# A change to a kernel

A Trainium2 kernel in raw Bass. Each change is traced through the code before it is run; then its result is given, and at the end why.

## The inputs

From the reference program:

~~~python
D_MODEL = 1024
BATCH = 1
SEQ = 1024
DEPTH = 1
DEC_BATCH = 8
DEC_SEQ = 4
PAST_LEN = 8192
PAGE_SIZE = 128
HGRN_KD = 128
HGRN_HEADS = D_MODEL // HGRN_KD
HGRN_VD = D_MODEL // HGRN_HEADS
HGRN_K = HGRN_HEADS * HGRN_KD
HGRN_V = HGRN_HEADS * HGRN_VD
CHUNK = 16
CONV_DIM = D_MODEL
CONV_WIDTH = 31
D_FF = -(-8 * D_MODEL // (3 * 256)) * 256
EPS = 1e-6
IN_SIZES = (HGRN_K, HGRN_K, HGRN_V, HGRN_V, CONV_DIM, CONV_DIM, D_MODEL, D_MODEL)
IN_COLS = sum(IN_SIZES)
IN_SPLITS = tuple(int(s) for s in np.cumsum(IN_SIZES)[:-1])
kernel_name = "hgrn2_conformer_gated_hybrid_step"
_drawn_inputs = setup_inputs
def setup_inputs(seed: int = 0) -> dict:
    key = jax.random.key(seed)
    ks = jax.random.split(key, 24)
    f32 = jnp.float32
    nrm = lambda k, shape, s: jax.random.normal(k, shape, f32) * s
    d = D_MODEL
    return {
        "x_prompt": nrm(ks[0], (BATCH, SEQ, d), 1.0),
        "x_sample": nrm(ks[1], (DEC_BATCH, DEC_SEQ, d), 1.0),
        "state_hgrn": nrm(ks[2], (DEPTH, DEC_BATCH, HGRN_HEADS, HGRN_KD, HGRN_VD), 0.5),
        "state_conv": nrm(ks[3], (DEPTH, DEC_BATCH, CONV_WIDTH - 1, CONV_DIM), 0.5),
        "c_prompt": nrm(ks[4], (BATCH, d), 1.0),
        "c_sample": nrm(ks[5], (DEC_BATCH, d), 1.0),
        "w_ada": nrm(ks[6], (DEPTH, d, 6 * d), 0.5 * d ** -0.5),
        "b_ada": nrm(ks[7], (DEPTH, 6 * d), 0.02),
        "norm_mix_w": 1.0 + nrm(ks[8], (DEPTH, d), 0.02),
        "w_in": nrm(ks[9], (DEPTH, d, IN_COLS), d ** -0.5),
        "b_in": nrm(ks[10], (DEPTH, IN_COLS), 0.02),
        "lb_logits": nrm(ks[11], (DEPTH + 1, HGRN_K), 1.0),
        "hgrn_norm_w": 1.0 + nrm(ks[12], (DEPTH, HGRN_V), 0.02),
        "conv_dw_w": nrm(ks[13], (DEPTH, CONV_WIDTH, CONV_DIM), CONV_WIDTH ** -0.5),
        "conv_dw_b": nrm(ks[14], (DEPTH, CONV_DIM), 0.02),
        "conv_ln_w": 1.0 + nrm(ks[15], (DEPTH, CONV_DIM), 0.02),
        "conv_ln_b": nrm(ks[16], (DEPTH, CONV_DIM), 0.02),
        "w_out": nrm(ks[17], (DEPTH, HGRN_V + CONV_DIM, d), (HGRN_V + CONV_DIM) ** -0.5),
        "norm_ffn_w": 1.0 + nrm(ks[18], (DEPTH, d), 0.02),
        "w_ffn_in": nrm(ks[19], (DEPTH, d, 2 * D_FF), d ** -0.5),
        "w_ffn_out": nrm(ks[20], (DEPTH, D_FF, d), D_FF ** -0.5),
        "norm_final_w": 1.0 + nrm(ks[21], (d,), 0.02),
    }
def setup_inputs(seed=0):
    import zlib
    import numpy as np
    out = dict(_drawn_inputs(seed))
    spreads = {}
    factors = {'norm_mix_w': 2.902,
     'hgrn_norm_w': 8.0,
     'conv_dw_b': 8.0,
     'conv_ln_w': 8.0,
     'conv_ln_b': 8.0,
     'norm_ffn_w': 8.0,
     'norm_final_w': 2.747}
    for name, (base, spread) in spreads.items():
        noise = np.random.default_rng([zlib.crc32(name.encode()), seed]).standard_normal(out[name].shape)
        drawn = base * np.exp(spread * noise) if base else spread * noise
        out[name] = __import__('jax').numpy.asarray(drawn.astype(out[name].dtype))
    for name, factor in factors.items():
        out[name] = (out[name] * factor).astype(out[name].dtype)
    return out
~~~

## The kernel

This version passes the check below. Parts that the changes do not touch are left out, as marked.

~~~python
from contextlib import ExitStack
import concourse.bass as bass
from concourse import mybir
F32, F32R, I32 = mybir.dt.float32, mybir.dt.float32r, mybir.dt.int32
ACT = mybir.ActivationFunctionType
ALU = mybir.AluOpType
ds = bass.ds
P = 128
D = 1024
NJ = D // P
TP = 1024
NS, LS = 8, 4
TS = NS * LS
T = TP + TS
G, GW = 3, T // 3
NC = TP // P
LV = 7
HB = P // 2
TAPS = 31
HIST = TAPS - 1
# ... lines 21 to 23 left out
NF = FF // P
NSEQ = 1 + NS
EPS = 1e-6
SQ, SF, SV, SOG, SA, SB, SGA, SGB = range(8)
ORDER = (SB, SA, SV, SQ, SF, SOG, SGA)
NT = len(ORDER)
SH1, SC1, G1, SH2, SC2, G2 = range(6)
NADA = 4
V_BIN, V_MIX, V_HN, V_DWB, V_LNW, V_LNB, V_FFN, V_FIN = 0, 64, 72, 80, 88, 96, 104, 112
NVA = 120
V_ADA, V_LB0, V_LB1 = NVA, NVA + 48, NVA + 56
NVB = 64
V_DW = NVA + NVB
NDW = TAPS * NJ
NVEC = V_DW + NDW
# ... lines 39 to 42 left out
SLOTS = 4
N_ADA1 = N_LV + 4
ADA_AT = {N_MISC: 0, N_ADA1: 1, N_SATT: 2, N_KTS: 3}
ADA_BACK = {N_ADA1: 0, N_SATT: 1, N_KTS: 2, N_OT2: 3}
ACT_FILLS = (N_VT0, N_VT1, N_KT0, N_KT1, N_O0, N_O1, N_OS)
# ... lines 48 to 54 stand in the diff
           ("rec", N_OS), ("lnr", 2)] + [("rec", n) for n in range(N_KVS0, NFILL)])
# ... lines 56 to 68 left out
TAIL_AT = {f: n for n, f in enumerate((0, 2, 4, 5, 7, 8, 10, 11))}
# ... lines 70 to 80 stand in the diff
M_FIRST = (6, 7, 12, 13, 4, 5, 14, 15, 10, 11, 8, 9, 0, 1, 2, 3)
# ... lines 82 to 84 left out
ROW_PARTS = ((0, 512), (512, 512), (1024, TS))
class Idx:
    def __init__(self, n, i=None, per=0):
        assert per % 2 == 0
        self.n, self.i, self.per = n, i, per
    def __add__(self, m):
        return Idx(self.n + m, self.i, self.per)
    @property
    def v(self):
        return self.n if self.i is None else self.i * self.per + self.n
    @property
    def half(self):
        return self.n // 2 if self.i is None else self.i * (self.per // 2) + self.n // 2
    @property
    def par(self):
        return self.n % 2
def wait(eng, sem, value):
    if isinstance(value, int) and value <= 0:
        return
    eng.wait_ge(sem, value)
# ... lines 105 to 126 left out
        self.eng, self.chain, self.n, self.last, self.met = eng, chain, 0, None, met
    def do(self, ins):
        ins.then_inc(self.chain, 1)
        self.n += 1
        self.last = (self.chain, self.n)
    def tell(self, ins, sem, value):
        ins.then_inc(sem, 1)
        self.last = (sem, value)
    def settle(self):
        if self.last:
            self.eng.wait_ge(*self.last)
# ... lines 138 to 144 left out
        self.n, self.last = 0, None
def program(nc, x_prompt, x_sample, state_hgrn, state_conv, c_prompt, c_sample, w_ada, b_ada, norm_mix_w, w_in, b_in,
# ... lines 147 to 149 left out
    win_v, wada_v, wout_v, wfi_v, wfo_v = (
        w[0].rearrange("(k p) n -> p k n", p=P) for w in (w_in, w_ada, w_out, w_ffn_in, w_ffn_out))
    merged = nc.dram_tensor("merged_scratch", (2 * NJ, P, T), F32, kind="Internal").ap()
    xt_dram = nc.dram_tensor("xt_scratch", (NJ, P, T), F32, kind="Internal").ap()
    hist_dram = nc.dram_tensor("hist_scratch", (NJ, P, NS * HIST), F32, kind="Internal").ap()
    def at(name, shape, dt, offset):
        return nc.alloc_sbuf_tensor_at(name, shape, dt, offset=offset)
# ... lines 157 to 168 left out
    EIGHT = NJ * T * 4
    A1 = 16512
    A2, B1, C1, C2, WR = (A1 + n * EIGHT for n in range(1, 6))
    DD, END = WR + 6 * 4096, nc.sbuf_usable_end
    LOW = (nc.sbuf_base + 31) // 32 * 32
# ... lines 174 to 179 stand in the diff
    h2_hi, h2_lo = at("h2_hi", [P, NJ, T], F32R, A1), at("h2_lo", [P, NJ, T], F32R, A2)
    act_hi, act_lo = at("act_hi", [P, NF, GW], F32R, B1), at("act_lo", [P, NF, GW], F32R, B1 + NF * GW * 4)
    ystage = at("ystage", [P, D], F32, B1 + (2 * NF + 1) * GW * 4)
    w_raw = [at(f"w_raw{i}", [P, 8, P], F32, WR + i * 4096) for i in range(2)]
    w_hi = [at(f"w_hi{i}", [P, 8, P], F32R, WR + (2 + i) * 4096) for i in range(2)]
    w_lo = [at(f"w_lo{i}", [P, 8, P], F32R, WR + (4 + i) * 4096) for i in range(2)]
    d = Place(DD, END)
    ta, tb = d("ta", [P, T]), d("tb", [P, T])
    tab = (ta, tb)
    ysum = d("ysum", [P, T])
    vec = d("vec", [P, NVEC])
    mod = d("mod", [P, 6 * NJ, NSEQ])
    low_place = Place(LOW, A1)
    ct = low_place("ct", [P, NJ, P // 4])
    fold = low_place("fold", [P, NSEQ])
    ident, ones = d("ident", [P, P]), d("ones", [P, 1])
    am = d("am", [P, NJ, NSEQ])
    lbs = d("lbs", [P, 4, NJ])
    ms9, rs9 = d("ms9", [P, NC + 1]), d("rs9", [P, NC + 1])
# ... lines 199 to 221 left out
    eps = low_place("eps", [P, 1])
    mhalf = low_place("mhalf", [P, NC + 1])
    h2buf = low_place("h2buf", [P, GW])
    vblk = at("vblk", [2 * TS, NS // 2, P], F32, r.where["ktok"])
    mbuf = [at(f"mbuf{i}", [P, GW], F32, low_place.where["otok"] + i * GW * 4) for i in range(MBUF)]
# ... lines 227 to 240 stand in the diff
        return ctx.enter_context(nc.semaphore(name))
    def two(name):
        return [sem(f"{name}{i}") for i in range(2)]
    w_loaded = two("w_loaded")
    w_hi_ready, w_split = sem("w_hi_ready"), sem("w_split")
    block_done = sem("block_done")
    z_free = two("z_free")
    fill_done, fill_evac = sem("fill_done"), two("fill_evac")
# ... lines 249 to 258 left out
    vchain, gchain = sem("vchain"), sem("gchain")
# ... lines 260 to 270 stand in the diff
    centred, ln_squared, ln_added, ln_recip = sem("centred"), sem("ln_squared"), sem("ln_added"), sem("ln_recip")
# ... lines 272 to 275 left out
    xr_loaded = [sem(f"xr_loaded{i}") for i in range(2 * G)]
# ... lines 277 to 282 left out
    def zfree(tile):
        return z_free[tile.par], tile.half + 1
# ... lines 285 to 298 left out
    def seqs(ap):
        return ap.rearrange("p (s t) -> p s t", t=LS)
    def per_seq(ap):
        return ap.unsqueeze(2).to_broadcast([P, NS, LS])
# ... lines 303 to 307 left out
            T // 2 + T // 4 + 224, T // 2 + T // 4 + 240)
# ... lines 309 to 316 stand in the diff
        return slice(g * GW, (g + 1) * GW)
# ... lines 318 to 325 left out
    with ctx:
        block = ctx.enter_context(nc.Block())
        @block.sync
        def _(sp):
            def load_block(b, src, n=8):
                wait_apart(sp, met, w_split, b.v if b.i is None and b.n < 2 else (b + (-1)).v)
                sp.dma_start(w_raw[b.par][:, 0:n, :], src).then_inc(w_loaded[b.par], 16)
            sp.dma_start(crow[0:1, :], c_prompt).then_inc(c_loaded, 16)
            sp.dma_start(crow[1:NSEQ, :], c_sample).then_inc(c_loaded, 16)
# ... lines 335 to 351 stand in the diff
                           (V_LNW, conv_ln_w), (V_LNB, conv_ln_b), (V_FFN, norm_ffn_w)):
                rows(row, 0, w[0].rearrange("(r c) -> r c", c=P))
            rows(V_FIN, 0, norm_final_w.rearrange("(r c) -> r c", c=P))
            rows(0, 1, b_ada[0].rearrange("(r c) -> r c", c=P))
            rows(V_LB0 - NVA, 1, lb_logits.rearrange("l (r c) -> (l r) c", c=P))
# ... lines 357 to 384 stand in the diff
                wait_apart(sp, met, *evac(fill))
                sp.dma_start(cv_prompt[0, 0, :, ds(hh.v * P, P)], urow[0:HIST, :]).then_inc(u_stored, 16)
# ... lines 387 to 396 left out
            def load_s0(hh):
                wait(sp, s0_stored, hh.v * 16)
# ... lines 399 to 410 left out
            def recurrence_io(j, hh, f, before, f_before):
# ... lines 412 to 415 left out
                if hh is not None:
# ... lines 417 to 426 left out
                    if j == 6:
# ... lines 428 to 436 stand in the diff
                        if not rec:
# ... lines 438 to 443 left out
            def load_m(c):
                g, m = divmod(c, M2)
                if g:
                    wait(sp, m_split, c - MBUF + 1)
# ... lines 448 to 524 left out
            def store_y(g, c):
                c0, m = CHUNKS[c]
                sp.wait_ge(*evac(Idx(R_Y + R_Y_GRP * g + 2 * c + 3)))
                t0 = g * GW + c0
# ... lines 529 to 551 left out
            sp.wait_ge(y_staged, 16 * (G - 1) * len(CHUNKS))
# ... lines 553 to 558 left out
        @block.tensor
# ... lines 560 to 624 stand in the diff
                for kt in range(n):
                    if before_row is not None:
# ... lines 627 to 631 left out
                    if kt == n - 1:
                        last.then_inc(block_done, 1)
                    for s in range(slots.count(kt)):
# ... lines 635 to 649 stand in the diff
                return transpose(out, in_, ident[0:m, 0:m])
# ... lines 651 to 664 left out
            def rec_fill(n, hh, fill, of):
                def ready(m):
                    pe.wait_ge(operands_ready, hh.v * NREADY + m)
                def read(m):
# ... lines 669 to 741 left out
                elif n == N_KVS0:
                    ready(R_VBLK)
                    both = bank, small(fill + 1)
                    mm(both[0][:, :], ktok_s[0:TS, :], vblk[0:TS, :, :], start=True, stop=True).then_inc(fill_done, 1)
# ... lines 746 to 758 left out
            def token_sums(bank, row, n):
                for c in range(0, n, P):
                    m = min(P, n - c)
# ... lines 762 to 776 stand in the diff
                n = at[0] - (at[0] > LAST_PAUSE)
                at[0] += 1
# ... lines 779 to 786 left out
                if kind == "mu":
                    if m == 0:
                        pe.wait_ge(ysum_ready, NJ)
                    t0, w = ROW_PARTS[m]
# ... lines 791 to 835 left out
            for g in range(G):
# ... lines 837 to 854 left out
                def hidden(kk):
                    return lambda kt: pe.wait_ge(a_ready, NF * g + 8 * kk + kt + 1)
                with pe.Fori(0, NJ // 2) as i:
                    for n in range(2):
                        t = Idx(T_FFN + T_GRP * g + NF + n, i, 2)
                        pe.wait_ge(*zfree(t + (-2)))
# ... lines 861 to 868 left out
        def _(dve):
            V = nc.vector
            st = Steps(dve, vchain, met)
# ... lines 872 to 952 stand in the diff
                dve.wait_ge(w_hi_ready, b.v + 1)
                st.tell(V.tensor_tensor(w_lo[b.par][:, 0:n, :], w_raw[b.par][:, 0:n, :],
                                        w_hi[b.par][:, 0:n, :].bitcast(F32), ALU.subtract), w_split, b.v + 1)
# ... lines 956 to 1110 left out
            def tile_read(j, h, t0):
                t = t0 + j
                kind = ORDER[j]
                if kind == SA:
                    dve.wait_ge(*zfree(t + (-1)))
                    dve.wait_ge(block_done, t.v + 1)
# ... lines 1117 to 1125 left out
                elif kind == SF:
                    dve.wait_ge(*zfree(t))
                    st.do(V.tensor_scalar(f[:, :], ta[:, :], lbcol(1, h.v), lbcol(0, h.v), ALU.mult, ALU.add))
                    st.tell(V.tensor_scalar(k[:, :], ta[:, :], lbcol(2, h.v), lbcol(1, h.v), ALU.mult, ALU.add),
                            fk_ready, h.v + 1)
# ... lines 1131 to 1138 stand in the diff
                        slot = SLOTS * j + s
                        n = fill_in_slot(slot)
                        if n == 0 and rec and h.i is None:
# ... lines 1142 to 1150 stand in the diff
            heads(dve, body, st.restart)
# ... lines 1152 to 1161 left out
            def scale(n):
# ... lines 1163 to 1295 left out
            for g in range(G):
# ... lines 1297 to 1334 left out
                def ffn_out(n, i, last_pass):
# ... lines 1336 to 1352 left out
                    count = j.v + NJ * g + 1
# ... lines 1354 to 1373 left out
        def _(act):
            A = nc.scalar.activation
            def hi(b, n=8):
                act.wait_ge(*loaded(b))
                if not (b.i is None and b.n < 2):
                    act.wait_ge(block_done, (b + (-1)).v)
                A(w_hi[b.par][:, 0:n, :], w_raw[b.par][:, 0:n, :], ACT.Copy).then_inc(w_hi_ready, 1)
            def root(parts, ready):
                for n, (m, cols) in enumerate(parts):
                    last = A(rs9[0:m, cols], ms9[0:m, cols], ACT.Sqrt)
                last.then_inc(ready, 1)
# ... lines 1385 to 1410 stand in the diff
                z, bias = z3(t.par), column(V_BIN + kind * NJ, h.v)
                if kind == SB:
                    wait(act, gate_ready, h.v)
                    A(g3(tb[:, :]), z, ACT.Sigmoid, bias=bias).then_inc(zfree(t)[0], 1)
                elif kind == SV:
                    if before is not None:
                        act.wait_ge(fill_done, (before + N_MISC).v + 1)
                    A(g3(v[:, :]), z, ACT.Identity, bias=bias).then_inc(zfree(t)[0], 1)
                elif kind == SQ:
                    act.wait_ge(u_ready, h.v + 1)
                    A(g3(tb[:, :]), z, ACT.Sigmoid, bias=bias).then_inc(sig_ready, 1)
                elif kind == SF:
                    act.wait_ge(samples_done, h.v + 1)
                    A(g3(ta[:, :]), z, ACT.Sigmoid, bias=bias).then_inc(zfree(t)[0], 1)
                elif kind == SOG:
                    act.wait_ge(*zfree(t + (-2)))
# ... lines 1427 to 1435 left out
            def fill_read(n, hh, fill):
                bank = R[fill.par]
                left, count = evac(fill)
                act.wait_ge(fill_done, fill.v + 1)
                if n in (N_VT0, N_VT1, N_KT0, N_KT1):
                    out, c = (vtok, 4 * (n - N_VT0)) if n < N_LV else (ktok, 4 * (n - N_KT0))
                    A(out[:, c:c + 4, :], bank[:, :].rearrange("p (c n) -> p c n", c=4), ACT.Copy).then_inc(left, 1)
                    return
                out, c, m = (otok_s, 0, 2) if n == N_OS else (otok, 4 * (n - N_O0), 4)
                col = 4 * (n - N_O0)
# ... lines 1446 to 1448 left out
                A(out[:, c:c + m, :], bank[:, 0:m * P].rearrange("p (c n) -> p c n", c=m), ACT.Copy).then_inc(left, 1)
                if n == N_OS:
                    act.wait_ge(o_squared, 3 * hh.v + 3)
                    A(ors[:, :], oss[:, :], ACT.Sqrt, bias=eps[:, :], scale=1.0 / P).then_inc(o_root, 1)
            def scale(hh):
                act.wait_ge(o_recip, hh.v + 1)
                for c in range(NC + 2):
                    own = otok[:, c, :] if c < NC else otok_s[:, c - NC, :]
                    last = A(own, own, ACT.Identity, scale=ors[:, c:c + 1])
# ... lines 1458 to 1464 stand in the diff
                        tile_read(SGA, h + (-1), t0 + (-1), None)
# ... lines 1466 to 1476 left out
            def gate_b(n):
                t = Idx(ZT + n)
                act.wait_ge(block_done, t.n + 1)
# ... lines 1480 to 1605 left out
        def _(pool):
            Q = nc.gpsimd
            st = Steps(pool, gchain, met)
            def low(b):
                pool.wait_ge(w_hi_ready, b.v + 1)
                st.tell(Q.tensor_tensor(w_lo[b.par][:, :, :], w_raw[b.par][:, :, :], w_hi[b.par][:, :, :].bitcast(F32),
                                        ALU.subtract), w_split, b.v + 1)
# ... lines 1613 to 1616 left out
            st.do(Q.memset(ident[:, :], 0.0))
# ... lines 1618 to 1633 stand in the diff
                    st.do(Q.memset(buf, 0.0))
                st.do(Q.memset(S[0:2 * TS, LVB, 0:2 * NS], 1.0))
# ... lines 1636 to 1728 left out
            def root(g):
                pool.wait_ge(*evac(Idx(R_X2 + 2 * g)))
                m = GW - 2 * P
                st.do(Q.tensor_tensor(rs9[:, 0:2], ms9[:, 0:2], mhalf[:, 0:2], ALU.pow))
                st.tell(Q.tensor_tensor(rs9[0:m, 2:3], ms9[0:m, 2:3], mhalf[0:m, 2:3], ALU.pow), x2_recip, g + 1)
# ... lines 1734 to 1776 left out
~~~

## The check

Each version is built for the chip and then run in the instruction-level simulator with its race detector on. The run must end, and the outputs must be finite and agree with the reference within bounds. A version can fail by a data race, a semaphore race, a deadlock, NaN or inf, wrong values, a read of memory that it has not written, or a refusal by the build. The simulator fills memory that was never written with NaN and refuses most reads of bytes that still belong to an earlier tile.

## Change 1, to the kernel above

~~~diff
--- before.py
+++ after.py
@@ -48,7 +48,7 @@
 ADA_COL, BACK_COL = 384, 368
 NREADY = LV + 2
 R_START, R_LEVEL, R_VBLK = 1, 2, LV + 2
-CONV_SLOT = 8
+CONV_SLOT, CONV_SLOT0, TAP_SLOT0 = 8, 14, 12
 REC7 = NFILL * (NJ - 1)
 LAST = ([("rec", n) for n in range(N_LV)] + [("mu", n) for n in range(3)] + [("rec", n) for n in range(N_LV, N_KV0)]
         + [("lnss", 0), ("rec", N_KV0), ("rec", N_KV1), ("lnr", 0), ("rec", N_O0), ("rec", N_O1), ("lnr", 1),
@@ -70,11 +70,10 @@
 STORE_AT = (7, 10, 13)
 PEELED = 14
 CHUNKS = tuple((c * P, min(P, GW - c * P)) for c in range((GW + P - 1) // P))
-P0_C, P0_VEC, P0_X = 0, 1, 2
-P0_HIST = P0_X + 2 * (NC + 1)
-P0_ADA = P0_HIST + 4
-P0_ROWS = P0_ADA + 1
-N0 = P0_ROWS + 3
+N_TURNS = 2 * (NC + 1)
+XN = 8
+WADA = 3
+HIST_SLOT = 2 * SLOTS
 XBUF = 4
 M2 = 2 * NJ
 MBUF = 7
@@ -174,6 +173,7 @@
     h_hi, h_lo = at("h_hi", [P, NJ, T], F32R, A1), at("h_lo", [P, NJ, T], F32R, A2)
     xt = at("xt", [P, NJ, T], F32, B1)
     yb = at("yb", [P, NJ, T], F32, B1)
+    xn, xh = at("xn", [P, XN, D], F32, A1), at("xh", [P, NJ, T], F32, A2)
     m_lo = [at("m_lo_a", [P, NJ, T], F32R, A1), at("m_lo_b", [P, NJ, T], F32R, A2)]
     m_hi = [at("m_hi_a", [P, NJ, T], F32R, C1), at("m_hi_b", [P, NJ, T], F32R, B1)]
     x2 = at("x2", [P, NJ, T], F32, C2)
@@ -227,14 +227,14 @@
     assert MBUF * GW * 4 <= (2 * NC + 4) * P * 4
     murow = at("murow", [P, T], F32, r.where["up"])
     e = Place(C1, WR)
-    ada_w = [e(f"ada_w{i}", [P, 8, 2 * P]) for i in range(2)]
+    crow = e("crow", [NSEQ, D])
+    hrow = e("hrow", [NS // 2 * HIST, 2, D])
+    csig = e("csig", [NSEQ, D])
+    ht = e("ht", [P, NJ, NS * HIST])
+    ada_w = [e(f"ada_w{i}", [P, 2, 8, P]) for i in range(WADA)]
     xrow = [e(f"xrow{i}", [P, D]) for i in range(XBUF)]
-    hrow = e("hrow", [NS // 2 * HIST, 2, D])
-    ht = e("ht", [P, NJ, NS * HIST])
-    crow, csig = e("crow", [NSEQ, D]), e("csig", [NSEQ, D])
     vrow = e("vrow", [P, 4, P])
-    xsq = e("xsq", [P, T])
-    hbuf = (ta, tb, xsq)
+    hbuf = (ta, tb, ysum)
     Z = [ctx.enter_context(nc.psum_tensor(f"Z{i}", [P, G, 512], F32)) for i in range(2)]
     R = [ctx.enter_context(nc.psum_tensor(f"R{i}", [P, 512], F32)) for i in range(2)]
     def sem(name):
@@ -260,11 +260,15 @@
     rows_loaded, c_loaded, hrow_loaded, hist_copied = (
         sem("rows_loaded"), sem("c_loaded"), sem("hrow_loaded"), sem("hist_copied"))
     x_loaded = [sem(f"x_loaded{i}") for i in range(XBUF)]
-    adaw_loaded, adaw_used, adaw_read = two("adaw_loaded"), sem("adaw_used"), sem("adaw_read")
+    adaw_loaded = [sem(f"adaw_loaded{i}") for i in range(WADA)]
+    ada_done, mod_read, am_ready = sem("ada_done"), sem("mod_read"), sem("am_ready")
+    x_turned, x_evac, xn_scaled, xn_turned, xn_evac = (
+        sem("x_turned"), sem("x_evac"), sem("xn_scaled"), sem("xn_turned"), sem("xn_evac"))
+    hist_turned, hist_evac = sem("hist_turned"), sem("hist_evac")
     csig_ready, c_ready, x_squared = (
         sem("csig_ready"), sem("c_ready"), sem("x_squared"))
     p0_done, p0_evac = sem("p0_done"), sem("p0_evac")
-    ms_ready, rms_root, rms_ready = sem("ms_ready"), sem("rms_root"), sem("rms_ready")
+    rms_ready = sem("rms_ready")
     lb_in, lb_exp = sem("lb_in"), sem("lb_exp")
     h_full, h_hi_ready, h_ready = sem("h_full"), sem("h_hi_ready"), sem("h_ready")
     xt_stored, ht_stored = sem("xt_stored"), sem("ht_stored")
@@ -309,8 +313,13 @@
     def totals(l):
         n = (T, T // 2, T // 4, 128, 64, 32, 16, 8)[l]
         return f[:, 0:T] if l == 0 else tot[:, T_AT[l]:T_AT[l] + n]
-    def p0_bank(n):
-        return Z[n // 3 % 2][:, n % 3, :]
+    def tokens(t):
+        return P if t < NC else TS
+    def turn_bank(normed, n):
+        return Z[normed][:, n % 3, :]
+    def turned(tensor, n):
+        t, hf = divmod(n, 2)
+        return tensor[:, 4 * hf:4 * hf + 4, t * P:t * P + tokens(t)]
     def rec7(n):
         return Idx(REC7 + LAST_AT[("rec", n)])
     def group(g):
@@ -335,17 +344,19 @@
             def load_x(t):
                 if t >= XBUF:
                     sp.wait_ge(x_squared, t - XBUF + 1)
-                    sp.wait_ge(p0_done, P0_X + 2 * (t - XBUF + 1))
+                    sp.wait_ge(xn_scaled, t - XBUF + 1)
+                    sp.wait_ge(x_turned, 2 * (t - XBUF + 1))
                 n = P if t < NC else TS
                 src = x_prompt[0, t * P:(t + 1) * P, :] if t < NC else x_sample.rearrange("s t d -> (s t) d")
                 sp.dma_start(xrow[t % XBUF][0:n, :], src).then_inc(x_loaded[t % XBUF], 16)
-            def load_ada_cols(n):
-                if n >= 2:
-                    sp.wait_ge(adaw_used, n - 1)
-                sp.dma_start(ada_w[n % 2][:, :, :], wada_v[:, :, n * 2 * P:(n + 1) * 2 * P]) \
-                    .then_inc(adaw_loaded[n % 2], 16)
-            load_x(0)
-            load_x(1)
+            def load_mod(j):
+                if j >= WADA:
+                    sp.wait_ge(ada_done, j - WADA + 1)
+                for sec in (SH1, SC1):
+                    sp.dma_start(ada_w[j % WADA][:, sec, :, :], wada_v[:, :, sec * D + j * P:sec * D + (j + 1) * P]) \
+                        .then_inc(adaw_loaded[j % WADA], 16)
+            for t in range(XBUF):
+                load_x(t)
             def rows(row, tile, src):
                 sp.dma_start(vrow[row:row + src.shape[0], tile, :], src).then_inc(rows_loaded, 16)
             for row, w in ((V_BIN, b_in), (V_MIX, norm_mix_w), (V_HN, hgrn_norm_w), (V_DWB, conv_dw_b),
@@ -357,28 +368,22 @@
             taps = conv_dw_w[0].rearrange("t (r c) -> (t r) c", c=P)
             for n in range(2):
                 rows(0, 2 + n, taps[n * NDW // 2:(n + 1) * NDW // 2, :])
-            load_ada_cols(0)
-            load_x(2)
-            load_ada_cols(1)
-            load_x(3)
+            load_mod(0)
+            for t in range(XBUF, NC + 1):
+                load_x(t)
+            load_mod(1)
+            for b in range(2):
+                load_block(Idx(b), win_v[:, :, ORDER[b] * D:ORDER[b] * D + P])
+            for j in range(2, NJ):
+                load_mod(j)
             old = state_conv[0].rearrange("(two s) w d -> two (s w) d", two=2)
             for m in range(2):
                 sp.dma_start(hrow[:, m, :], old[m]).then_inc(hrow_loaded, 16)
-            for n in range(2, 8):
-                load_ada_cols(n)
-                if n + 2 <= NC:
-                    load_x(n + 2)
-            for b in range(2):
-                load_block(Idx(b), win_v[:, :, ORDER[b] * D:ORDER[b] * D + P])
+            sp.wait_ge(x_evac, N_TURNS)
+            sp.dma_start(xt_dram.rearrange("j p t -> p j t"), xt[:, :, :]).then_inc(xt_stored, 16)
             sp.dma_start(cv_sample[0, :, 0:HIST - LS, :], state_conv[0, :, LS:HIST, :]).then_inc(hist_copied, 16)
-            sp.wait_ge(p0_evac, P0_ROWS)
-            sp.dma_start(hist_dram.rearrange("j p w -> p j w"), ht[:, :, :]).then_inc(ht_stored, 16)
-            sp.dma_start(xt_dram.rearrange("j p t -> p j t"), xt[:, :, :]).then_inc(xt_stored, 16)
-            sp.wait_ge(ht_stored, 16)
-            sp.wait_ge(xt_stored, 16)
-            sp.wait_ge(x_squared, NC + 1)
+            sp.wait_ge(ada_done, NJ)
             sp.wait_ge(h_ready, NJ)
-            sp.wait_ge(adaw_used, 8)
             def load_ada(hh, p):
                 sp.dma_start(aw[:, :, :], wada_v[:, :, ds(hh.v * P + (G1 + p) * D, P)]).then_inc(ada_loaded, 16)
             def store_urow(hh, fill):
@@ -428,9 +433,13 @@
                         store_state(hh, f + N_KV1)
             def body(h, t0, f, rec):
                 for j in range(NT):
-                    load_block(t0 + j, win_v[:, :, ds(h.v * P + ORDER[j] * D, P)]) if not (
-                        h.i is None and h.n == 0 and j < 2) else None
-                    if j == 1:
+                    first = h.i is None and h.n == 0
+                    load_block(t0 + j, win_v[:, :, ds(h.v * P + ORDER[j] * D, P)]) if not (first and j < 2) else None
+                    if j == (2 if first else 1):
+                        if first:
+                            sp.wait_ge(hist_evac, 4)
+                            sp.dma_start(hist_dram.rearrange("j p w -> p j w"), ht[:, :, :]).then_inc(ht_stored, 16)
+                            sp.wait_ge(ht_stored, 16)
                         wait(sp, conv_done, h.v)
                         sp.dma_start(us[:, :, 0:HIST], hist_dram[ds(h.v, 1), :, :].rearrange(
                             "o p (s w) -> (o p) s w", w=HIST)).then_inc(hist_loaded, 16)
@@ -560,65 +569,78 @@
         def _(pe):
             mm, transpose = nc.tensor.matmul, nc.tensor.transpose
             pe.wait_ge(const_ready, 2)
-            def fill0(n):
-                if n >= 6:
-                    pe.wait_ge(p0_evac, n - 5)
-                return p0_bank(n)
             pe.wait_ge(c_ready, 1)
-            bank = fill0(P0_C)
             for j in range(NJ):
-                last = transpose(bank[:, j * NSEQ:(j + 1) * NSEQ], crow[:, j * P:(j + 1) * P], ident[0:NSEQ, 0:NSEQ])
+                last = transpose(R[0][:, j * NSEQ:(j + 1) * NSEQ], crow[:, j * P:(j + 1) * P], ident[0:NSEQ, 0:NSEQ])
             last.then_inc(p0_done, 1)
-            pe.wait_ge(rows_loaded, 16 * 12)
-            bank, col = fill0(P0_VEC), 0
-            for tile, n in enumerate((NVA, NVB, NDW // 2, NDW // 2)):
-                last = transpose(bank[:, col:col + n], vrow[0:n, tile, :], ident[0:n, 0:n])
-                col += n
-            last.then_inc(p0_done, 1)
-            def ada_cols(n):
-                pe.wait_ge(adaw_loaded[n % 2], 16 * (n // 2 + 1))
-                if n >= 2:
-                    pe.wait_ge(adaw_read, n - 1)
-                for kt in range(NJ):
-                    last = mm(R[n % 2][0:NSEQ, 0:2 * P], ct[:, kt, 0:NSEQ], ada_w[n % 2][:, kt, :],
-                              start=kt == 0, stop=kt == NJ - 1)
-                last.then_inc(adaw_used, 1)
-            pe.wait_ge(p0_evac, P0_C + 1)
+            def vectors():
+                pe.wait_ge(rows_loaded, 16 * 12)
+                col = 0
+                for tile, n in enumerate((NVA, NVB, NDW // 2, NDW // 2)):
+                    last = transpose(R[1][:, col:col + n], vrow[0:n, tile, :], ident[0:n, 0:n])
+                    col += n
+                last.then_inc(p0_done, 1)
+            def turn(t, row, normed, done, read):
+                m = tokens(t)
+                for n in range(2 * t, 2 * t + 2):
+                    wait(pe, read, n - 2)
+                    bank = turn_bank(normed, n)
+                    for j in range(4):
+                        last = transpose(bank[:, j * m:(j + 1) * m], row[0:m, (4 * (n % 2) + j) * P:(4 * (n % 2) + j + 1) * P],
+                                         ident[0:m, 0:m])
+                    last.then_inc(done, 1)
+            def turn_normed(t):
+                pe.wait_ge(xn_scaled, t + 1)
+                turn(t, xn[:, t % XN, :], 1, xn_turned, xn_evac)
             for t in range(NC + 1):
                 pe.wait_ge(x_loaded[t % XBUF], 16 * (t // XBUF + 1))
-                m = P if t < NC else TS
-                for hf in range(2):
-                    bank = fill0(P0_X + 2 * t + hf)
-                    for j in range(4):
-                        last = transpose(bank[:, j * m:(j + 1) * m],
-                                         xrow[t % XBUF][0:m, (4 * hf + j) * P:(4 * hf + j + 1) * P], ident[0:m, 0:m])
-                    last.then_inc(p0_done, 1)
-                if t < 8:
-                    ada_cols(t)
-            pe.wait_ge(hrow_loaded, 32)
-            m = NS // 2 * HIST
-            for n in range(4):
-                bank = fill0(P0_HIST + n)
+                turn(t, xrow[t % XBUF], 0, x_turned, x_evac)
+                if t:
+                    turn_normed(t - 1)
+                if t == 2:
+                    vectors()
+            turn_normed(NC)
+            def conditioning(j):
+                pe.wait_ge(adaw_loaded[j % WADA], 32 * (j // WADA + 1))
+                if j < 2:
+                    pe.wait_ge(p0_evac, 2)
+                wait(pe, mod_read, j - 1)
+                for sec in (SH1, SC1):
+                    for kt in range(NJ):
+                        last = mm(R[j % 2][:, sec * 16:sec * 16 + NSEQ], ada_w[j % WADA][:, sec, kt, :],
+                                  ct[:, kt, 0:NSEQ], start=kt == 0, stop=kt == NJ - 1)
+                last.then_inc(ada_done, 1)
+            def first_tiles():
+                pe.wait_ge(x_evac, N_TURNS)
+                pe.wait_ge(xn_evac, N_TURNS)
+                for j in range(2):
+                    conditioning(j)
+                for kt in range(NJ):
+                    if kt + 2 < NJ:
+                        conditioning(kt + 2)
+                    if kt == 0:
+                        pe.wait_ge(w_split, 2)
+                    pe.wait_ge(h_ready, kt + 1)
+                    for b in range(2):
+                        for m, (w, x) in enumerate(((w_hi[b], h_hi), (w_hi[b], h_lo), (w_lo[b], h_hi))):
+                            for g in range(G):
+                                last = mm(Z[b][:, g, 0:GW], w[:, kt, :], x[:, kt, g * GW:(g + 1) * GW],
+                                          start=kt == 0 and m == 0, stop=kt == NJ - 1 and m == 2)
+                        if kt == NJ - 1:
+                            last.then_inc(block_done, 1)
+            def hist_turn(n):
+                if n == 0:
+                    pe.wait_ge(hrow_loaded, 32)
+                    pe.wait_ge(mod_read, NJ)
+                wait(pe, hist_evac, n - 1)
+                m = NS // 2 * HIST
                 for j in range(2):
                     for row_tile in range(2):
                         c = (2 * j + row_tile) * m
-                        last = transpose(bank[:, c:c + m], hrow[:, row_tile, (2 * n + j) * P:(2 * n + j + 1) * P],
+                        last = transpose(R[n % 2][:, c:c + m], hrow[:, row_tile, (2 * n + j) * P:(2 * n + j + 1) * P],
                                          ident[0:m, 0:m])
-                last.then_inc(p0_done, 1)
-            bank = fill0(P0_ADA)
-            pe.wait_ge(adaw_read, 8)
-            for j in range(2 * NJ):
-                last = transpose(bank[:, j * NSEQ:(j + 1) * NSEQ],
-                                 tab[j // NJ][0:NSEQ, j % NJ * P:(j % NJ + 1) * P], ident[0:NSEQ, 0:NSEQ])
-            last.then_inc(p0_done, 1)
-            pe.wait_ge(rms_ready, 1)
-            for n, (t0, w) in enumerate(ROW_PARTS):
-                bank = fill0(P0_ROWS + n)
-                for c in range(0, w, P):
-                    m = min(P, w - c)
-                    last = mm(bank[:, c:c + m], rs9[0:m, (t0 + c) // P:(t0 + c) // P + 1].to_broadcast([m, P]),
-                              ident[0:m, 0:m], start=True, stop=True)
-                last.then_inc(p0_done, 1)
+                last.then_inc(hist_turned, 1)
+            first_tiles()
             def products(b, outs, n, hi, lo, first, last_block, at_slot=None, slots=(), before_row=None):
                 whi, wlo = w_hi[b.par], w_lo[b.par]
                 pe.wait_ge(w_split, b.v + 1)
@@ -635,15 +657,14 @@
                         at_slot()
             def z_tile(b, at_slot=None, slots=(), before_row=None):
                 t = b
-                if t.i is None and t.n < 2:
-                    pe.wait_ge(p0_evac, N0)
-                else:
-                    pe.wait_ge(*zfree(t + (-2)))
+                pe.wait_ge(*zfree(t + (-2)))
                 products(b, [Z[t.par][:, g, 0:GW] for g in range(G)], NJ,
                          lambda kt, g: h_hi[:, kt, g * GW:(g + 1) * GW], lambda kt, g: h_lo[:, kt, g * GW:(g + 1) * GW],
                          True, True, at_slot, slots, before_row)
             def small(fill):
-                if not (fill.i is None and fill.n < 2):
+                if fill.i is None and fill.n < 2:
+                    pe.wait_ge(hist_evac, 4)
+                else:
                     pe.wait_ge(*evac(fill + (-2)))
                 return R[fill.par]
             def tr(out, in_, m):
@@ -762,15 +783,17 @@
                     last = mm(bank[0:m, c // P:c // P + 1], row[:, c:c + m], ones[:, :], start=True, stop=True)
                 return last
             def body(h, t0, f, rec):
-                at = [0]
+                first = h.i is None and h.n == 0
+                at = [HIST_SLOT if first else 0]
                 def slot():
+                    if first and at[0] < HIST_SLOT + 4:
+                        hist_turn(at[0] - HIST_SLOT)
                     n = fill_in_slot(at[0])
                     if rec and n is not None:
                         rec_fill(n, h + (-1), f + n, lambda m: f + m)
                     at[0] += 1
-                for j in range(NT):
-                    first = h.i is None and h.n == 0 and j == 0
-                    z_tile(t0 + j, slot, (1, 3, 5, 7), (lambda kt: pe.wait_ge(h_ready, kt + 1)) if first else None)
+                for j in range(2 if first else 0, NT):
+                    z_tile(t0 + j, slot, (1, 3, 5, 7))
             heads(pe, body, lambda: None)
             at = [0]
             def last_slot():
@@ -872,81 +895,74 @@
             dve.wait_ge(c_loaded, 32)
             dve.wait_ge(csig_ready, 1)
             st.tell(V.tensor_tensor(crow[:, :], crow[:, :], csig[:, :], ALU.mult), c_ready, 1)
-            def evac0(n, out, in_):
+            def first_evac(n, out, in_):
                 dve.wait_ge(p0_done, n + 1)
                 st.tell(V.tensor_copy(out, in_), p0_evac, n + 1)
-            evac0(P0_C, ct[:, :, 0:NSEQ], p0_bank(P0_C)[:, 0:NJ * NSEQ].rearrange("p (j s) -> p j s", s=NSEQ))
-            evac0(P0_VEC, vec[:, :], p0_bank(P0_VEC)[:, 0:NVEC])
+            first_evac(0, ct[:, :, 0:NSEQ], R[0][:, 0:NJ * NSEQ].rearrange("p (j s) -> p j s", s=NSEQ))
             def scales(sec, w):
                 st.settle()
                 st.do(V.tensor_scalar(am[:, :, :], mod[:, sec * NJ:(sec + 1) * NJ, :], 1.0, None, ALU.add))
                 st.settle()
                 st.do(V.tensor_tensor(am[:, :, :], am[:, :, :], vec[:, w:w + NJ].unsqueeze(2).to_broadcast(
                     [P, NJ, NSEQ]), ALU.mult))
-            l0, l1 = vec[:, V_LB0:V_LB0 + NJ], vec[:, V_LB1:V_LB1 + NJ]
-            st.settle()
-            st.do(V.tensor_tensor(lbs[:, 3, :], l0, l1, ALU.max))
-            st.settle()
-            st.do(V.tensor_tensor(lbs[:, 0, :], l0, lbs[:, 3, :], ALU.subtract))
-            st.tell(V.tensor_tensor(lbs[:, 1, :], l1, lbs[:, 3, :], ALU.subtract), lb_in, 1)
+            def lower_bounds_in():
+                l0, l1 = vec[:, V_LB0:V_LB0 + NJ], vec[:, V_LB1:V_LB1 + NJ]
+                st.settle()
+                st.do(V.tensor_tensor(lbs[:, 3, :], l0, l1, ALU.max))
+                st.settle()
+                st.do(V.tensor_tensor(lbs[:, 0, :], l0, lbs[:, 3, :], ALU.subtract))
+                st.tell(V.tensor_tensor(lbs[:, 1, :], l1, lbs[:, 3, :], ALU.subtract), lb_in, 1)
+            def lower_bounds():
+                dve.wait_ge(lb_exp, 1)
+                st.do(V.tensor_tensor(lbs[:, 3, :], lbs[:, 0, :], lbs[:, 1, :], ALU.add))
+                st.settle()
+                st.do(V.reciprocal(lbs[:, 3, :], lbs[:, 3, :]))
+                st.settle()
+                st.do(V.tensor_tensor(lbs[:, 0, :], lbs[:, 0, :], lbs[:, 3, :], ALU.mult))
+                st.settle()
+                st.do(V.tensor_scalar(lbs[:, 1, :], lbs[:, 0, :], -1.0, 1.0, ALU.mult, ALU.add))
+                st.do(V.tensor_scalar(lbs[:, 2, :], lbs[:, 0, :], 1.0, None, ALU.subtract))
+            def normed_evac(t):
+                for n in range(2 * t, 2 * t + 2):
+                    dve.wait_ge(xn_turned, n + 1)
+                    st.tell(V.tensor_copy(turned(xh, n), turn_bank(1, n)[:, 0:4 * tokens(t)].rearrange(
+                        "p (j t) -> p j t", j=4)), xn_evac, n + 1)
             for t in range(NC + 1):
-                m = P if t < NC else TS
-                for hf in range(2):
-                    n = P0_X + 2 * t + hf
-                    evac0(n, xt[:, 4 * hf:4 * hf + 4, t * P:t * P + m],
-                          p0_bank(n)[:, 0:4 * m].rearrange("p (j t) -> p j t", j=4))
-                if t < 8:
-                    dve.wait_ge(adaw_used, t + 1)
-                    st.tell(V.tensor_copy(tab[t // 4][0:NSEQ, t % 4 * 2 * P:(t % 4 + 1) * 2 * P],
-                                          R[t % 2][0:NSEQ, 0:2 * P]),
-                            adaw_read, t + 1)
-            dve.wait_ge(x_squared, NC + 1)
-            st.do(V.tensor_scalar(ms9[:, 0:NC], ms9[:, 0:NC], 1.0 / D, EPS, ALU.mult, ALU.add))
-            st.tell(V.tensor_scalar(ms9[0:TS, NC:NC + 1], ms9[0:TS, NC:NC + 1], 1.0 / D, EPS, ALU.mult, ALU.add),
-                    ms_ready, 1)
-            for n in range(4):
-                evac0(P0_HIST + n, ht[:, 2 * n:2 * n + 2, :].rearrange("p j w -> p (j w)"),
-                      p0_bank(P0_HIST + n)[:, 0:2 * NS * HIST])
-            dve.wait_ge(p0_done, P0_ADA + 1)
-            st.tell(V.tensor_tensor(mod[:, 0:2 * NJ, :],
-                                    p0_bank(P0_ADA)[:, 0:2 * NJ * NSEQ].rearrange("p (j s) -> p j s", s=NSEQ),
-                                    vec[:, V_ADA:V_ADA + 2 * NJ].unsqueeze(2).to_broadcast([P, 2 * NJ, NSEQ]),
-                                    ALU.add), p0_evac, P0_ADA + 1)
-            scales(SC1, V_MIX)
-            dve.wait_ge(lb_exp, 1)
-            st.do(V.tensor_tensor(lbs[:, 3, :], lbs[:, 0, :], lbs[:, 1, :], ALU.add))
-            st.settle()
-            st.do(V.reciprocal(lbs[:, 3, :], lbs[:, 3, :]))
-            st.settle()
-            st.do(V.tensor_tensor(lbs[:, 0, :], lbs[:, 0, :], lbs[:, 3, :], ALU.mult))
-            st.settle()
-            st.do(V.tensor_scalar(lbs[:, 1, :], lbs[:, 0, :], -1.0, 1.0, ALU.mult, ALU.add))
-            st.do(V.tensor_scalar(lbs[:, 2, :], lbs[:, 0, :], 1.0, None, ALU.subtract))
-            dve.wait_ge(rms_root, 1)
-            st.do(V.reciprocal(rs9[:, 0:NC], rs9[:, 0:NC]))
-            st.tell(V.reciprocal(rs9[0:TS, NC:NC + 1], rs9[0:TS, NC:NC + 1]), rms_ready, 1)
-            for n, (t0, w) in enumerate(ROW_PARTS):
-                evac0(P0_ROWS + n, ysum[:, t0:t0 + w], p0_bank(P0_ROWS + n)[:, 0:w])
-            def modulate(out, x, row, j, shift, t0, t1, full, count):
-                n = min(t1, TP) - t0
-                ins = V.scalar_tensor_tensor(out[:, 0:n], x[:, 0:n], am[:, j, 0:1], row[:, 0:n], ALU.mult, ALU.mult)
-                if t1 <= TP:
-                    st.tell(ins, full, count)
-                    return
-                st.do(ins)
-                s = seqs(out[:, n:n + TS])
-                st.do(V.tensor_tensor(s, seqs(x[:, n:n + TS]), seqs(row[:, n:n + TS]), ALU.mult))
-                st.settle()
-                st.do(V.tensor_tensor(s, s, per_seq(am[:, j, 1:NSEQ]), ALU.mult))
-                st.settle()
-                st.tell(V.tensor_tensor(s, s, per_seq(mod[:, shift * NJ + j, 1:NSEQ]), ALU.add), full, count)
-            st.settle()
+                m = tokens(t)
+                dve.wait_ge(rms_ready, t + 1)
+                wait(dve, xn_turned, 2 * (t - XN + 1))
+                st.tell(V.tensor_scalar(xn[0:m, t % XN, :], xrow[t % XBUF][0:m, :], rs9[0:m, t:t + 1], None, ALU.mult),
+                        xn_scaled, t + 1)
+                if t:
+                    normed_evac(t - 1)
+                if t == 3:
+                    first_evac(1, vec[:, :], R[1][:, 0:NVEC])
+                    lower_bounds_in()
+            normed_evac(NC)
+            lower_bounds()
+            def modulate(j):
+                def add_bias(sec):
+                    return V.tensor_scalar(mod[:, sec * NJ + j, :], R[j % 2][:, sec * 16:sec * 16 + NSEQ],
+                                           vec[:, V_ADA + sec * NJ + j:V_ADA + sec * NJ + j + 1], None, ALU.add)
+                dve.wait_ge(ada_done, j + 1)
+                st.do(add_bias(SH1))
+                st.tell(add_bias(SC1), mod_read, j + 1)
+                st.settle()
+                st.tell(V.tensor_scalar(am[:, j, :], mod[:, SC1 * NJ + j, :], ones[:, :], vec[:, V_MIX + j:V_MIX + j + 1],
+                                        ALU.add, ALU.mult), am_ready, j + 1)
+                st.settle()
+                buf = hbuf[j % 3]
+                st.do(V.tensor_scalar(buf[:, 0:TP], xh[:, j, 0:TP], am[:, j, 0:1], mod[:, SH1 * NJ + j, 0:1],
+                                      ALU.mult, ALU.add))
+                s = seqs(buf[:, TP:T])
+                st.do(V.tensor_tensor(s, seqs(xh[:, j, TP:T]), per_seq(am[:, j, 1:NSEQ]), ALU.mult))
+                st.settle()
+                st.tell(V.tensor_tensor(s, s, per_seq(mod[:, SH1 * NJ + j, 1:NSEQ]), ALU.add), h_full, j + 1)
+                dve.wait_ge(h_hi_ready, j + 1)
+                st.tell(V.tensor_tensor(h_lo[:, j, :], buf[:, 0:T], h_hi[:, j, :].bitcast(F32), ALU.subtract), h_ready,
+                        j + 1)
             for j in range(NJ):
-                wait(dve, h_ready, j - 2)
-                modulate(hbuf[j % 3][:, 0:T], xt[:, j, :], ysum[:, :], j, SH1, 0, T, h_full, j + 1)
-            dve.wait_ge(h_ready, NJ)
-            dve.wait_ge(xt_stored, 16)
-            dve.wait_ge(ht_stored, 16)
+                modulate(j)
             st.do(V.memset(up[:, 0:HIST], 0.0))
             st.restart()
             def low(b, n=8):
@@ -1131,8 +1147,11 @@
             def body(h, t0, fl, rec):
                 taps = iter(range(TAPS))
                 hh = h + (-1)
+                first = h.i is None and h.n == 0
+                conv_at, taps_from = (CONV_SLOT0, TAP_SLOT0) if first else (CONV_SLOT, CONV_SLOT + 1)
                 for j in range(NT):
-                    low(t0 + (j + 1))
+                    if not (first and j == 0):
+                        low(t0 + (j + 1))
                     if j:
                         tile_read(j - 1, h, t0)
                     for s in range(SLOTS):
@@ -1142,9 +1161,16 @@
                             dve.wait_ge(masks_ready, 1)
                         if rec and n is not None:
                             rec_evac(n, hh, fl + n)
-                        if slot == CONV_SLOT:
+                        if first and HIST_SLOT <= slot < HIST_SLOT + 4:
+                            n = slot - HIST_SLOT
+                            dve.wait_ge(hist_turned, n + 1)
+                            st.tell(V.tensor_copy(ht[:, 2 * n:2 * n + 2, :].rearrange("p j w -> p (j w)"),
+                                                  R[n % 2][:, 0:2 * NS * HIST]), hist_evac, n + 1)
+                        if slot == conv_at:
                             conv_samples(h)
-                        elif slot > CONV_SLOT:
+                        if slot >= taps_from:
+                            if first and slot == taps_from:
+                                dve.wait_ge(xt_stored, 16)
                             for tap in (next(taps, None), next(taps, None)):
                                 if tap is not None:
                                     conv_tap(tap, h)
@@ -1385,26 +1411,32 @@
             NINE = ((P, slice(0, NC)), (TS, slice(NC, NC + 1)))
             act.wait_ge(c_loaded, 32)
             A(csig[:, :], crow[:, :], ACT.Sigmoid).then_inc(csig_ready, 1)
+            def turned_evac(t):
+                for n in range(2 * t, 2 * t + 2):
+                    act.wait_ge(x_turned, n + 1)
+                    A(turned(xt, n), turn_bank(0, n)[:, 0:4 * tokens(t)].rearrange("p (j t) -> p j t", j=4),
+                      ACT.Copy).then_inc(x_evac, 1)
             for t in range(NC + 1):
-                m = P if t < NC else TS
+                m = tokens(t)
                 act.wait_ge(x_loaded[t % XBUF], 16 * (t // XBUF + 1))
                 wait(act, x_squared, t)
-                A(xsq[0:m, 0:D], xrow[t % XBUF][0:m, :], ACT.Square, accum_out=ms9[0:m, t:t + 1]).then_inc(x_squared, 1)
-            act.wait_ge(lb_in, 1)
-            A(lbs[:, 0, :], lbs[:, 0, :], ACT.Exp)
-            A(lbs[:, 1, :], lbs[:, 1, :], ACT.Exp).then_inc(lb_exp, 1)
-            act.wait_ge(ms_ready, 1)
-            root(NINE, rms_root)
-            hi(Idx(0))
-            def shift_and_round(buf, n, m, hi_out, col, full, count, ready):
-                act.wait_ge(full, count)
-                bias = mod[:, col, 0:1]
-                A(hi_out[:, 0:n], buf[:, 0:n], ACT.Identity, bias=bias)
-                if m > n:
-                    A(hi_out[:, n:m], buf[:, n:m], ACT.Copy)
-                A(buf[:, 0:n], buf[:, 0:n], ACT.Identity, bias=bias).then_inc(ready, 1)
+                A(ysum[0:m, 0:D], xrow[t % XBUF][0:m, :], ACT.Square, accum_out=ms9[0:m, t:t + 1]).then_inc(x_squared, 1)
+                if t:
+                    turned_evac(t - 1)
+                if t == 5:
+                    act.wait_ge(lb_in, 1)
+                    A(lbs[:, 0, :], lbs[:, 0, :], ACT.Exp)
+                    A(lbs[:, 1, :], lbs[:, 1, :], ACT.Exp).then_inc(lb_exp, 1)
+            turned_evac(NC)
             for j in range(NJ):
-                shift_and_round(hbuf[j % 3], TP, T, h_hi[:, j, :], SH1 * NJ + j, h_full, j + 1, h_hi_ready)
+                act.wait_ge(am_ready, j + 1)
+                A(h_hi[:, j, 0:TP], xh[:, j, 0:TP], ACT.Identity, bias=mod[:, SH1 * NJ + j, 0:1], scale=am[:, j, 0:1])
+                act.wait_ge(h_full, j + 1)
+                A(h_hi[:, j, TP:T], hbuf[j % 3][:, TP:T], ACT.Copy).then_inc(h_hi_ready, 1)
+                if j == 0:
+                    for b in range(2):
+                        hi(Idx(b))
+            A(ms9[:, 0:1], eps[:, :], ACT.Sigmoid)
             def tile_read(kind, h, t, before):
                 if not (t.i is None and t.n < 0):
                     act.wait_ge(block_done, t.v + 1)
@@ -1458,7 +1490,8 @@
                 last.then_inc(o_scaled, 1)
             def body(h, t0, f, rec):
                 for j in range(NT):
-                    hi(t0 + (j + 1))
+                    if not (h.i is None and h.n == 0 and j == 0):
+                        hi(t0 + (j + 1))
                     if j:
                         tile_read(ORDER[j - 1], h, t0 + (j - 1), f if rec else None)
                     elif rec:
@@ -1618,16 +1651,16 @@
             st.settle()
             st.tell(Q.affine_select(out=ident[:, :], in_=ident[:, :], compare_op=ALU.not_equal, fill=1.0, base=0,
                                     pattern=[[-1, P]], channel_multiplier=1), const_ready, 2)
-            low(Idx(0))
-            for j in range(NJ):
-                pool.wait_ge(h_hi_ready, j + 1)
-                st.tell(Q.tensor_tensor(h_lo[:, j, :], hbuf[j % 3][:, 0:T], h_hi[:, j, :].bitcast(F32), ALU.subtract),
-                        h_ready, j + 1)
+            for t in range(NC + 1):
+                m = tokens(t)
+                pool.wait_ge(x_squared, t + 1)
+                st.do(Q.tensor_scalar(ms9[0:m, t:t + 1], ms9[0:m, t:t + 1], 1.0 / D, EPS, ALU.mult, ALU.add))
+                st.settle()
+                st.tell(Q.tensor_tensor(rs9[0:m, t:t + 1], ms9[0:m, t:t + 1], mhalf[0:m, t:t + 1], ALU.pow),
+                        rms_ready, t + 1)
+            for b in range(2):
+                low(Idx(b))
             pool.wait_ge(h_ready, NJ)
-            pool.wait_ge(adaw_used, 8)
-            pool.wait_ge(x_squared, NC + 1)
-            pool.wait_ge(ht_stored, 16)
-            pool.wait_ge(xt_stored, 16)
             st.restart()
             def make_masks():
                 for buf in (att[:, :, :], attc[:, :, :], att_s[:, :], smask[:, :, :].bitcast(F32)):
~~~

### Trace

1. The hunks in order.
 - Constants: the `P0_*` numbers go. `CONV_SLOT0, TAP_SLOT0` = 14, 12 arrive, with `N_TURNS` = 18, `XN` = 8, `WADA` = 3 and `HIST_SLOT` = 8.
 - SBUF: `xn` at A1 (under `h_hi`) and `xh` at A2 (under `h_lo`). The area C1..WR is reordered, `ada_w` becomes three tiles, and `ysum` replaces `xsq` in `hbuf`.
 - Semaphores: `adaw_loaded` x3, `ada_done`, `mod_read`, `am_ready`, the `x_*`/`xn_*` set, `hist_turned` and `hist_evac`.
 - SP: new load order. The store of `ht` moves into the first head at j = 2.
 - PE: raw turns go through Z[0], normed turns through Z[1], conditioning through R. `first_tiles` runs blocks 0 and 1 together, and `hist_turn` fills slots 8..11.
 - DVE: scales rows, evacuates Z[1], runs `modulate(j)`, evacuates history at slots 8..11 and shifts the conv slots.
 - ACT: evacuates Z[0], writes `h_hi`, and runs hi(0), hi(1).
 - Pool: `pow` per token tile, then low(0), low(1).

2. Space in C1..WR. EIGHT = 8*1056*4 = 33792, so the area holds 67584 bytes. The tiles are crow 4096, hrow 8192, csig 4096, ht 7680, ada_w 3*8192 = 24576, xrow 16384 and vrow 2048, in all 67072. It fits with 512 spare. `xn` is 32768 against 33792.

3. Row turns. PE turn n waits `x_evac` >= n-2, which is the evacuation of n-3, the last user of bank n%3. For n = 0..2 there is no wait, n = 3 waits 1, and n = 17 waits 15. Z[1] works alike with `xn_evac`. Is `xrow[0]` overwritten too early by load_x(4)? It waits `x_squared` 1, `xn_scaled` 1 and `x_turned` 2, which covers all three readers. `xn` slot 0 is rewritten at t = 8 after `xn_turned` 2.

4. Does the start-up loop close on itself? DVE at t = 3 needs `p0_done` 2, which PE gives at t = 2 once the 12 row DMAs land; SP issues those before load_x(4). ACT at t = 5 needs `lb_in` from DVE t = 3. The order is acyclic.

5. Aliases. ACT first writes `h_hi` after `am_ready` 1. DVE gives that after `normed_evac(NC)` waited `xn_turned` 18, so no read of `xn` remains. `h_lo[:, j]` overwrites `xh[:, j]`, which ACT reads for `h_hi`; `dve.wait_ge(h_hi_ready, j + 1)` stands before the write. `hbuf[2]` is `ysum`, the target of ACT's squares. DVE has `rms_ready` 9 by then, and pool gave that after `x_squared` 9.

6. Conditioning. `ada_w[j % 3]` gets two DMAs, and the waits are 32, 32, 32, 64, ..., 96, each a full total. Reload j waits `ada_done` j-2. R[j%2] waits `mod_read` j-1, and `p0_evac` 2 covers j = 0, 1. The second group's first matmul clears bits over the bank but not data, as the Trainium skill's PSUM page states; the finished SH1 columns keep their values. `am` takes the scalars `ones` and a `vec` column, both [P, 1].

7. Blocks 0 and 1. `load_block(Idx(1))` waits `w_split` 1, which is pool's low(0) after ACT's hi(0). hi(0) follows `h_full` 1, which follows conditioning(0), whose weights SP issued earlier with load_mod(0). This passes. hi(1) then finds block 1, and SP goes on to load_mod(2). At kt = 0 PE waits `w_split` 2 after conditioning(2). At kt = 7 `block_done` becomes 1, then 2.

8. First head, SP. At j = 0, 1 nothing is loaded, and j = 2 runs `load_block(t0 + 2)`, which waits `w_split` 1. Then, still at j = 2: `sp.wait_ge(hist_evac, 4)`, the store of `ht`, its wait, and the load of `us`. Only at j = 3 does SP issue `load_block(t0 + 3)`. The preload loop covers `range(2)` only, so block 3 has no earlier load in the printed lines.

9. First head, DVE. j = 0 skips `low`. j = 1 runs low(2), which waits `w_hi_ready` 3. ACT's hi(2) at its j = 1 needs block 2, which SP loaded, and `block_done` 1. That passes. Then come tile_read(0) and slots 4..7. At j = 2 the first statement is `low(t0 + (j + 1))` = low(3), with `dve.wait_ge(w_hi_ready, b.v + 1)` = 4. The history evacuations sit in `if first and HIST_SLOT <= slot < HIST_SLOT + 4`, slots 8..11, so inside j = 2 but after low(3).

10. Who raises `w_hi_ready` to 4? It counts hi(0), hi(1), hi(2), hi(3). The fourth is ACT's `hi(t0 + (j + 1))` at j = 2, which begins with `act.wait_ge(*loaded(b))` for b = 3. The body of `loaded` is left out; `w_loaded[1]` has had 16 from block 1 and gets its second 16 only from block 3.

11. Could `hist_evac` reach 4 another way? The only printed increments are `st.tell(..., hist_evac, n + 1)` in the DVE body at slots 8..11. PE can turn history 0 and 1 during tile 2, but `wait(pe, hist_evac, n - 1)` stops turn 2. So the circle is: SP waits `hist_evac` 4, from DVE slot 11; DVE waits `w_hi_ready` 4, from ACT hi(3); ACT waits for block 3; SP issues block 3 after its wait. DMA timing does not change it.

12. Remaining places. Taps in the first head use slots 12..27, two each, 32 places for 31 taps. The wait on `xt_stored` stands before the first tap and before `conv_samples` at 14, so `xt` is not overwritten early. The bodies of `conv_tap` and `conv_samples` are left out. `small` for fills 0 and 1 waits `hist_evac` 4. Pool's removed store waits concern writes that follow in left-out lines, which the printed text cannot settle.

13. Weighing. The start-up, aliases and bank reuse hold by their waits. The circle in steps 8 to 11 involves SP, ACT and DVE in the first head's third tile and is met on every schedule, before any output is complete. The forecast is a deadlock: the run should stop with SP waiting on `hist_evac`, DVE on `w_hi_ready` and ACT on block 3's load.

Verdict before the run: it deadlocks (chance of passing: 4 in 100).

### Result

The version deadlocked.

~~~text
DeadlockException: Deadlock detected!
simulate(): machine quiescent with 41 timeline(s) still parked — deadlock:
  core 0 I-10118: parked on SemWait { wait: SyncWait { sync_type: semaphore, id: 102, ant_name: Some("w_hi_ready"), wait_mode: sem_ge_imm, wait_value: Some(4), wait_reg: None }, receive_overhead_ns: 7 }
  core 0 I-13412: parked on SemWait { wait: SyncWait { sync_type: semaphore, id: 101, ant_name: Some("w_loaded1"), wait_mode: sem_ge_imm, wait_value: Some(32), wait_reg: None }, receive_overhead_ns: 4 }
  core 0 I-15264: parked on SemWait { wait: SyncWait { sync_type: semaphore, id: 106, ant_name: Some("z_free1"), wait_mode: sem_ge_imm, wait_value: Some(3), wait_reg: None }, receive_overhead_ns: 8 }
  core 0 I-1855: parked on SemWait { wait: SyncWait { sync_type: semaphore, id: 154, ant_name: Some("hist_evac"), wait_mode: sem_ge_imm, wait_value: Some(1), wait_reg: None }, receive_overhead_ns: 29 }
[cut]
~~~

## Trying a fix

Steps 8 to 11 already found this fault. `hist_evac` parked at 1 is PE's `hist_turn(2)`, `w_hi_ready` at 4 is `low(3)`, and `w_loaded1` at 32 is ACT's `hi(3)`. Block 3's load must precede SP's wait for `hist_evac` 4.

~~~diff
--- before.py
+++ after.py
@@ -436,5 +436,5 @@
                     first = h.i is None and h.n == 0
                     load_block(t0 + j, win_v[:, :, ds(h.v * P + ORDER[j] * D, P)]) if not (first and j < 2) else None
-                    if j == (2 if first else 1):
+                    if j == (3 if first else 1):
                         if first:
                             sp.wait_ge(hist_evac, 4)
~~~

At j = 3 SP issues block 3 first, which needs only `w_split` 2. Then `hi(3)`, `low(3)` and slots 8 to 11 can run and raise `hist_evac` to 4. The load of `us` still precedes SP's block 4, while `conv_samples` stands at slot 14. No address or count changes. The main risk is a hidden race: Pool and DVE no longer wait for `ht_stored` before early writes whose addresses are left out, and `ht` now lives slightly longer. Chance of passing: 66 in 100.

The patched version passed the check.

The run confirms that the check passes with the `ht` store, its wait and the `us` load at j = 3; the patched version was not run on a chip. The patch cures the circle and keeps the history turns in slots 8 to 11. SP's block 4 now queues behind the `ht` store and its wait. The risk named for left-out addresses did not show in this run, and no hunk was tested alone.

## Why change 1 failed

The rule comes from the code: each engine runs its waits in program order, so waits that form a circle across SP, DVE and ACT can never be met. Before the change no wait on `hist_evac` existed: `ht` was stored before the heads, after `sp.wait_ge(p0_evac, P0_ROWS)`, so no block load of the first head stood behind a wait for history work done inside that head. A chip would hang too, as the semaphores would never reach these values.

The trace in hindsight. Steps 8 to 11 decided it, and they hold: step 10 derived the missing second 16 of `w_loaded[1]`, and step 11 the stop at PE's third history turn. Step 10 noted that the body of `loaded` is left out; the message settles that doubt. The space total of 67072 bytes, the `adaw_loaded` waits of 32, 64 and 96, and the 32 tap places all recount. The patched version keeps the start-up, aliasing and bank reuse of steps 2 to 7 and passes, which agrees with those closings in the simulator. It also answers step 12's doubts on `conv_samples`, `conv_tap` and pool's removed waits, for the check only. Step 12 puts the writes after pool's removed waits in left-out lines; the first of them, the memsets in `make_masks`, are printed, and it is their addresses that are left out. No second fault showed.

To carry over. When a wait is put into a loop that also issues loads, list which later load each other engine needs before it can raise that semaphore, and check that this load is issued ahead of the wait. Here the consumer works one block ahead, in `low(t0 + (j + 1))`, so the wait at j = 2 blocked block 3.
